# A change to a kernel

A Trainium2 kernel in Tile. Each change is traced through the code before it is run; then its result is given, and at the end why.

## The inputs

From the reference program:

~~~python
D_MODEL = 1024
BATCH = 1
SEQ = 512
DEPTH = 2
GRID_W = 64
CTX_LEN = 256
D_FF = 4 * D_MODEL
N_MOD = 6
MLA_HEADS = 8
QK_NOPE = 64
QK_ROPE = 32
QK_DIM = QK_NOPE + QK_ROPE
V_DIM = 64
MLA_WIDTH = MLA_HEADS * V_DIM
Q_LORA = 256
KV_LORA = 128
AXIS_DIM = QK_ROPE // 2
ROPE_THETA = 10000.0
Q_BLOCK = 128
SM_SCALE = 1.0 / math.sqrt(QK_DIM)
CONF_WIDTH = 256
CONF_K = 31
SC_WIDTH = 256
SC_K = 3
MIX_WIDTH = MLA_WIDTH + CONF_WIDTH + SC_WIDTH
Q_END = Q_LORA
KV_START = Q_END
KV_END = KV_START + KV_LORA
ROPE_END = KV_END + QK_ROPE
CONF_END = ROPE_END + 2 * CONF_WIDTH
IN_WIDTH = CONF_END + 3 * SC_WIDTH
EPS = 1e-6
DN_HEADS = 4
DN_DK = 128
DN_DV = 128
DN_CONV = 4
DN_CHUNK = 64
DN_WIDTH = DN_HEADS * DN_DV
POOL_WINDOWS = (2, 4, 8, 16)
POOL_GROUP = 128
POOL_WIDTH = POOL_GROUP * len(POOL_WINDOWS)
SA_HEADS = 4
SA_HEAD_DIM = 128
SA_WIDTH = SA_HEADS * SA_HEAD_DIM
IDX_HEADS = 4
IDX_DIM = 64
TOPK_MAX = 256
NORM_EPS = 1e-6
N_BRANCH = 3
BRANCH_WIDTH = 512
def setup_inputs(seed=0):
    out = dict(first_inputs(seed))
    for name, value in second_inputs(seed + 1).items():
        if name != "x":
            out[name + "_2"] = value
    return out
def setup_inputs(seed=0):
    import zlib
    import numpy as np
    out = dict(_drawn_inputs(seed))
    spreads = {}
    factors = {'g_q': 7.514,
     'conf_dw_b': 5.848,
     'conf_ln_g': 3.876,
     'conf_ln_b': 8.0,
     'norm_g_2': 3.262,
     'gate_b_2': 8.0,
     'dn_onorm_2': 8.0,
     'q_norm_2': 8.0,
     'k_norm_2': 8.0}
    for name, (base, spread) in spreads.items():
        noise = np.random.default_rng([zlib.crc32(name.encode()), seed]).standard_normal(out[name].shape)
        drawn = base * np.exp(spread * noise) if base else spread * noise
        out[name] = jnp.asarray(drawn.astype(out[name].dtype))
    for name, factor in factors.items():
        out[name] = (out[name] * factor).astype(out[name].dtype)
    return out
~~~

## The kernel

This version passes the check below. Parts that the changes do not touch are left out, as marked.

~~~python
import heapq
import math
from contextlib import ExitStack
import numpy as np
import concourse.bass as bass
import concourse.tile as tile
from concourse import mybir
F32 = mybir.dt.float32
F32R = mybir.dt.float32r
BF16 = mybir.dt.bfloat16
AF = mybir.ActivationFunctionType
OP = mybir.AluOpType
AX = mybir.AxisListType.X
D = 1024
SEQ = 512
CTX = 256
NL = 2
FF = 4096
EPS = 1e-6
IN1 = 1696
IN2 = 8524
SM = 1.0 / math.sqrt(96)
NEG = -1e30
GONE = -3e38
UMIX = 15 + SEQ + 30 + CTX + 15
# ... lines 26 to 29 left out
    row, col = (pos // 64).astype(f), (pos % 64).astype(f)
# ... lines 31 to 40 left out
    kr = np.stack([cos, sin * sgn], 1).reshape(4, 128, 2, 32)
    t["tk"] = np.ascontiguousarray(kr.transpose(1, 0, 2, 3))
    def half(dim):
        iv = (f(10000.0) ** (-np.arange(0, dim, 2, dtype=f) / f(dim))).astype(f)
        a = np.arange(SEQ, dtype=f)[:, None] * iv[None, :]
        c, s = np.cos(a).astype(f), np.sin(a).astype(f)
        e = np.stack([np.concatenate([c, c], 1), np.concatenate([-s, s], 1)], 1)
        return np.ascontiguousarray(e.reshape(4, 128, 2, dim).transpose(1, 0, 2, 3))
# ... lines 49 to 64 left out
TABLES = _shape_tables()
class Banks:
    def __init__(self, n):
        self.last = np.zeros(n)
    def take(self, k):
        win = np.lib.stride_tricks.sliding_window_view(self.last, k).max(1)
        s = int(win.argmin())
        assert win[s] < np.inf, f"no room for {k} banks"
        self.last[s:s + k] = np.inf
        return s
    def give(self, s, k, when):
        self.last[s:s + k] = when
class Engine:
    def __init__(self, core, fixed, each):
        self.core, self.fixed, self.each, self.free = core, fixed, each, 0.0
    def __getattr__(self, name):
        def op(*a, **k):
            n = max([int(np.prod(x.shape[1:])) for x in a if hasattr(x, "shape")])
            self.free = max(self.free, self.core.us) + self.fixed + n * self.each
        return op
class Rehearsal:
    def __init__(self):
        self.us = 0.0
        self.tensor = self
        self.vector = Engine(self, 0.1, 1 / 960)
        self.scalar = Engine(self, 0.2, 1 / 1200)
        self.gpsimd = Engine(self, 0.15, 1 / 500)
        self.sync = Engine(self, 0.0, 0.0)
    def late(self):
        return max(self.us, self.vector.free, self.scalar.free, self.gpsimd.free)
    def matmul(self, ps, l, r, **k):
        n = int(np.prod(r.shape[1:]))
        self.us += (max(n, 256) if r.dtype == F32R else 4 * max(n, 128)) / 2400
    def transpose(self, *a):
        self.us += 256 / 2400
def pack(blocks, cells):
    B = np.array(blocks, float)
    first = []
    for spare in SPARES:
        for _ in range(TRIES):
# ... lines 105 to 112 left out
SPARES, TRIES = (16.0, 8.0, 4.0, 2.0, 1.0, 0.0), 30
FLOOR = 60.0
KEY = lambda B: lambda i: (-min(int((B[i, 4] - B[i, 3]) / 100), 3), -B[i, 0], B[i, 1] - B[i, 2])
# ... lines 116 to 118 left out
        k, a, b, ta, tb, early = B[i]
# ... lines 120 to 133 left out
class Weave:
    def __init__(self):
        self.q, self.now, self.n = [], 0.0, 0
    def add(self, gen, rate=1.0, delay=0.0):
        self.n += 1
        heapq.heappush(self.q, (self.now + delay, self.n, gen, rate))
        return self
    def run(self, until=None):
        for _ in self.steps():
            if until and until():
                break
    def steps(self):
        while self.q:
            self.now, n, gen, rate = heapq.heappop(self.q)
            try:
                c = next(gen)
            except StopIteration:
                continue
            heapq.heappush(self.q, (self.now + c * rate, n, gen, rate))
            yield c
def drain(gen):
    for _ in gen:
        pass
class Net:
    CELLS = 800
    def __init__(self, tc, ins, tabs, out, ctx=None, space=None, plan=None, banks=()):
# ... lines 160 to 162 left out
        if plan is None:
            self.nc = Rehearsal()
            self.space = tc.nc.alloc_sbuf_tensor("space", [128, 64 * self.CELLS], F32)
# ... lines 166 to 169 left out
        pool = lambda name, **k: ctx.enter_context(tc.tile_pool(name=name, bufs=1, **k))
# ... lines 171 to 173 left out
        self.bank = self.pp.tile([128, 8 * 512], F32, name="bank")
    def shaped(self, ap, shape):
        if len(shape) > 1:
            d = "abcd"[:len(shape)]
            ap = ap.rearrange(f"p ({' '.join(d)}) -> p {' '.join(d)}", **dict(zip(d, shape)))
        return ap
    def stand_in(self, p, shape, dt=F32):
        ap = self.space.ap()[:p, :int(np.prod(shape))]
        return self.shaped(ap.bitcast(dt) if dt != F32 else ap, shape)
    def tile(self, pool, shape, dt, **k):
        return pool.tile(shape, dt, **k) if self.plan else self.stand_in(shape[0], shape[1:], dt)
    def A(self, *shape, dt=F32, p=128, lead=0.0):
        n = int(np.prod(shape))
        k = -(-n // 64)
        i = len(self.log)
        self.log.append([k, self.steps, None, getattr(self.nc, "us", 0), None, lead])
        self.steps += 1
        if self.plan is None:
            ap = self.stand_in(p, shape, dt)
        else:
            key = self.plan[i], k, dt
            if key not in self.placed:
                self.placed[key] = self.nc.alloc_sbuf_tensor_at(
                    f"at_{key[0]}_{k}_{'r' if dt == F32R else 'f'}", [128, k * 64], dt, offset=self.at + 256 * key[0]).ap()
            ap = self.shaped(self.placed[key][:p, :n], shape)
        self.held[id(ap)] = ap, i
        return ap
    def HL(self, *shape):
        return self.A(*shape, dt=F32R), self.A(*shape, dt=F32R)
    def P(self, *shape, p=128):
        n = int(np.prod(shape))
        k = -(-n // 512)
        s = self.order.pop() if self.plan else self.banks.take(k)
        if not self.plan:
            self.order.append(s)
        ap = self.shaped(self.bank[:p, s * 512:s * 512 + n], shape) if self.plan else self.stand_in(p, shape)
        self.held[id(ap)] = ap, (s, k)
        return ap
    def F(self, *aps):
        for ap in aps:
            if isinstance(ap, (tuple, list)):
                self.F(*ap)
                continue
            _, x = self.held.pop(id(ap))
            if isinstance(x, tuple):
                if not self.plan:
                    self.banks.give(*x, self.nc.late())
            else:
                self.log[x][2], self.log[x][4] = self.steps, 0 if self.plan else self.nc.late()
                self.steps += 1
    def m(self, *shape, name="m", p=128):
        n = int(np.prod(shape))
        assert n <= 64
        big = n > 8
        return self.tile(self.mp, [p, *shape], F32, name=name, tag="m64" if big else "m8", bufs=4 if big else 48)
    def dram(self, shape):
        self.nd += 1
        if self.plan is None:
            return self.i["w_mlp_out"][0][:shape[0], :shape[1]]
        return self.dp.tile(shape, F32, name=f"d{self.nd}", tag=f"d{self.nd}")
    def split(self, src, hi, lo, pool=False):
        self.nc.scalar.copy(hi, src)
        (self.nc.gpsimd if pool else self.nc.vector).tensor_tensor(lo, src, hi.bitcast(F32), op=OP.subtract)
    def raw(self, *shape):
        return self.A(*shape, lead=self.RAW)
    def parts(self, raw, pool=False):
        d = [self.A(*raw.shape[1:], dt=F32R, lead=self.PART) for _ in range(2)]
        self.split(raw, *d, pool)
        self.F(raw)
        return d
    RAW, PART = 16.0, 8.0
    def w(self, src, *shape, pool=False):
        r = self.raw(*shape)
        self.nc.sync.dma_start(r, src)
        return self.parts(r, pool)
    def w_tm(self, W, k0, c0, n, **kw):
        return self.w(W[k0 * 128:(k0 + 2) * 128, c0:c0 + n].rearrange("(k p) n -> p k n", p=128), 2, n, **kw)
    def w_fm(self, W, k0, nk, c0, **kw):
        return self.w(W[k0 * 128:(k0 + nk) * 128, c0:c0 + 128].rearrange("(k p) n -> p k n", p=128),
                      nk, 128, **kw)
    def mm3(self, ps, L, R, start, stop):
        mm = self.nc.tensor.matmul
        mm(ps, L[1], R[0], start=start, stop=False)
        mm(ps, L[0], R[1], start=False, stop=False)
        mm(ps, L[0], R[0], start=False, stop=stop)
    def fm(self, ps, w, parts, apart=False, nk=8):
        mm = self.nc.tensor.matmul
        todo, o = [], 0
        for hl, a, b in parts:
            todo.append((hl, a, b, o))
            o += b - a
        for group in ([[x] for x in todo] if apart else [todo]):
            n = sum(b - a for _, a, b, _ in group)
            for k in range(nk):
                for j, (x, y) in enumerate(((1, 0), (0, 1), (0, 0))):
                    for hl, a, b, o in group:
                        mm(ps[:, o:o + b - a], w[x][:, k], hl[y][:, k, a:b], start=k == 0 and j == 0,
                           stop=k == nk - 1 and j == 2)
                yield 3 * n / 2400.0
    def rstd(self, ms, n):
        nc = self.nc
        r = self.m(n, name="rstd")
        nc.gpsimd.tensor_scalar(r, ms, EPS, None, op0=OP.add)
        nc.gpsimd.tensor_tensor(r, r, self.nhalf[:, 0:1].to_broadcast([128, n]), op=OP.pow)
        return r
    def row_rstd(self, sq, out):
        nc = self.nc
        T = out.shape[1]
        n = T // 128
        ps = self.P(n)
        for t in range(n):
            for j, s in enumerate(sq):
                nc.tensor.matmul(ps[:, t:t + 1], s[:, t * 128:t * 128 + 128], self.ones[:, 0:1],
                                 start=j == 0, stop=j == len(sq) - 1)
        ms = self.m(n, name="rms")
# ... lines 289 to 292 left out
        d, ps = self.A(n, 128), self.P(n, 128)
        for t in range(n):
            nc.vector.tensor_scalar(d[:, t], self.ident, r[:, t:t + 1], None, op0=OP.mult)
            nc.tensor.matmul(ps[:, t], self.ones, d[:, t], start=True, stop=True)
        nc.scalar.copy(out.rearrange("p (n f) -> p n f", n=n), ps)
        self.F(d, ps)
    def consts(self):
        nc = self.nc
        self.ident = self.tile(self.cp, [128, 128], F32, name="ident")
        nc.gpsimd.memset(self.ident, 1.0)
        nc.gpsimd.affine_select(self.ident, self.ident, pattern=[[-1, 128]], compare_op=OP.is_equal,
                                fill=0.0, base=0, channel_multiplier=1)
        self.nhalf = self.tile(self.cp, [128, 1], F32, name="nhalf")
        nc.gpsimd.memset(self.nhalf, -0.5)
        self.ones = self.tile(self.cp, [128, 128], F32, name="ones")
        nc.gpsimd.memset(self.ones, 1.0)
    def cols(self, parts, n, out, post=None, dma=None):
        nc = self.nc
        rows = self.A(128)
        k = 0
        for ap in parts:
            m = ap.shape[0]
            (dma or nc.sync.dma_start)(rows[k:k + m], ap)
            k += m
        assert k == n
        ps = self.P(128)
        nc.tensor.transpose(ps[:, :n], rows[:n], self.ident[:n, :n])
        post(out, ps[:, :n]) if post else nc.vector.tensor_copy(out, ps[:, :n])
        self.F(rows, ps)
    def X(self):
        x = self.A(1025)
        self.nc.gpsimd.memset(x[:, 1024:1025], 32.0 * EPS ** 0.5)
        return x
    def prenorm(self, xt, S, B, hl, tok):
        nc = self.nc
        xn = self.A(1025)
        ms = self.m(1, name="ms")
        nc.scalar.activation(xn, xt, AF.Square, scale=1.0 / 32.0, accum_out=ms)
        nc.gpsimd.tensor_tensor(ms, ms, self.nhalf, op=OP.pow)
        nc.vector.tensor_scalar(xn[:, :1024], xt[:, :1024], ms, None, op0=OP.mult)
        def turn():
            ps = self.P(8, 128)
            for k in range(8):
                nc.tensor.transpose(ps[:, k], xn[:, k * 128:(k + 1) * 128], self.ident)
            self.F(xn)
            y = self.A(8, 128)
            for k in range(4):
                for k, act in ((k, True), (k + 4, False)):
                    if act and B is None:
                        nc.scalar.activation(y[:, k], ps[:, k], AF.Copy, scale=S[:, k:k + 1])
                    elif act:
                        nc.scalar.activation(y[:, k], ps[:, k], AF.Identity, scale=S[:, k:k + 1], bias=B[:, k:k + 1])
                    elif B is None:
                        nc.vector.tensor_scalar(y[:, k], ps[:, k], S[:, k:k + 1], None, op0=OP.mult)
                    else:
                        nc.vector.tensor_scalar(y[:, k], ps[:, k], S[:, k:k + 1], B[:, k:k + 1], op0=OP.mult, op1=OP.add)
            self.F(ps)
            s = slice(tok, tok + 128)
            for h in range(2):
                k = slice(4 * h, 4 * h + 4)
                nc.scalar.copy(hl[0][:, k, s], y[:, k])
                nc.vector.tensor_tensor(hl[1][:, k, s], y[:, k], hl[0][:, k, s].bitcast(F32), op=OP.subtract)
            self.F(y)
        return turn
    def put_scaled(self, hi, lo, src, g):
        nc = self.nc
        if g is None:
            self.split(src, hi, lo)
            return
        nc.scalar.activation(hi, src, AF.Copy, scale=g)
        nc.vector.scalar_tensor_tensor(lo, src, g, hi.bitcast(F32), op0=OP.mult, op1=OP.subtract)
    def softmax(self, P, ps):
        nc = self.nc
        mx = self.m(3, name="mx")
        nc.vector.tensor_reduce(mx[:, 0:1], ps, axis=AX, op=OP.max, negate=True)
        nc.scalar.activation(P, ps, AF.Exp, bias=mx[:, 0:1], accum_out=mx[:, 1:2])
        nc.vector.reciprocal(mx[:, 2:3], mx[:, 1:2])
        nc.gpsimd.tensor_scalar(P, P, mx[:, 2:3], 1.0, op0=OP.mult, op1=OP.mult)
    def cond(self):
        nc = self.nc
        rows, th = self.A(128, p=16), self.A(128, p=16)
        nc.scalar.dma_start(rows[0:8], self.i["c"].rearrange("b (k f) -> (b k) f", f=128))
        nc.scalar.dma_start(rows[8:16], self.i["c_ctx"].rearrange("(k f) -> k f", f=128))
        nc.scalar.activation(th, rows, AF.Tanh, scale=0.5)
        nc.vector.scalar_tensor_tensor(th, th, 1.0, rows, op0=OP.add, op1=OP.mult)
        ps = self.P(16)
        nc.tensor.transpose(ps, th, self.ident[:16, :16])
        self.sT = self.A(8, 32)
        nc.vector.memset(self.sT, 0.0)
        nc.vector.tensor_scalar(self.sT[:, :, 0:2], ps.rearrange("p (v k) -> p k v", v=2), 0.5, None, op0=OP.mult)
        self.F(rows, th, ps)
    def layer_cols(self, i, c):
        nc, I = self.nc, self.i
        dma = (nc.sync if i else nc.scalar).dma_start
        vec = lambda n: I[n][i].rearrange("(k f) -> k f", f=128)
        A = self.A(103)
        self.cols([vec("b_mod"), vec("g_pre_mix"), vec("g_pre_mlp"), vec("g_post_mix"), vec("g_post_mlp"),
                   vec("g_q"), vec("g_kv"), vec("g_branch"), vec("conf_dw_b"),
                   I["sc_dw_w"][i].rearrange("t (k f) -> (t k) f", f=128), vec("conf_ln_g"), vec("conf_ln_b")],
                  103, A, dma=dma)
        B = self.A(31, 2)
        self.cols([I["conf_dw_w"][i].rearrange("t (k f) -> (t k) f", f=128)], 62, B, dma=dma,
                  post=lambda o, ps: nc.vector.tensor_scalar(o, ps.rearrange("p (t k) -> p t k", k=2), 0.5, None,
                                                             op0=OP.mult))
        c.update(b_mod=A[:, 0:48], g_pre_mix=A[:, 48:56], g_pre_mlp=A[:, 56:64], g_post_mix=A[:, 64:72],
                 g_post_mlp=A[:, 72:80], g_q=A[:, 80:82], g_kv=A[:, 82:83], g_branch=A[:, 83:91],
                 cb=A[:, 91:93], sw=A[:, 93:99].rearrange("p (t k) -> p t k", k=2), cw=B, lg=A[:, 99:101], lb=A[:, 101:103])
        nc.vector.tensor_scalar(A[:, 87:89], A[:, 87:89], 0.5, None, op0=OP.mult)
        c["mod"] = self.A(48, 2)
        c["sc"] = self.A(2, 8, 2)
        c["gate"] = [self.dram([16, 128]), self.dram([16, 128])]
        c["all"] = [A, B, c["mod"], c["sc"]]
    def mod_scale(self, c, s):
        g = c["g_pre_mlp" if s else "g_pre_mix"]
        m = c["mod"][:, 24 * s + 8:24 * s + 16]
        self.nc.vector.scalar_tensor_tensor(c["sc"][:, s], m, 1.0, g[:, :, None].to_broadcast([128, 8, 2]),
                                            op0=OP.add, op1=OP.mult)
    def mod_gate(self, c, s):
        nc = self.nc
        g = c["g_post_mlp" if s else "g_post_mix"]
        t, r = self.A(16), self.A(128, p=16)
        nc.vector.tensor_tensor(t.rearrange("p (k v) -> p k v", v=2), c["mod"][:, 24 * s + 16:24 * s + 24],
                                g[:, :, None].to_broadcast([128, 8, 2]), op=OP.mult)
        ps = self.P(128, p=16)
        nc.tensor.transpose(ps, t, self.ident)
        nc.vector.tensor_copy(r, ps)
        nc.gpsimd.dma_start(c["gate"][s], r)
        self.F(t, r, ps)
    def mods(self, i, c, chunks, ahead=2):
        nc = self.nc
        W = self.i["w_mod"][i]
        units = [(n, u) for n in chunks for u in range(4)]
        raws = []
        for j, (n, u) in enumerate(units):
            while len(raws) < min(j + 1 + ahead, len(units)):
                x, y = units[len(raws)]
                r = self.A(2, 512)
                nc.sync.dma_start(r, W[y * 256:(y + 1) * 256, x * 512:(x + 1) * 512].rearrange("(k p) n -> p k n", p=128))
                raws.append(r)
            if u == 0:
                ps = self.P(512)
            for kk in range(2):
                k = 2 * u + kk
                q = 32 * (k % 4)
                nc.tensor.matmul(ps[q:q + 32], self.sT[:, k], raws[j][:, kk], start=k < 4, stop=k >= 4)
            self.F(raws[j])
            yield 0.5
            if u < 3:
                continue
            row = self.A(512)
            nc.scalar.copy(row, ps)
            self.F(ps)
            yield 0.3
            pt = self.P(4, 128)
            for b in range(4):
                nc.tensor.transpose(pt[:, b], row[:, b * 128:(b + 1) * 128], self.ident)
            self.F(row)
            m = c["mod"][:, 4 * n:4 * n + 4]
            nc.vector.tensor_reduce(m, pt.rearrange("p b (j v) -> p b v j", v=32)[:, :, 0:2], axis=AX, op=OP.add)
            self.F(pt)
            nc.vector.tensor_tensor(m, m, c["b_mod"][:, 4 * n:4 * n + 4, None].to_broadcast([128, 4, 2]), op=OP.add)
            if n == 3:
                self.mod_scale(c, 0)
            elif n == 5:
                self.mod_gate(c, 0)
            elif n == 9:
                self.mod_scale(c, 1)
            elif n == 11:
                self.mod_gate(c, 1)
            yield 0.5
    def gate_row(self, c, s, v):
        t = self.A(8, 128)
        self.nc.sync.dma_start(t, c["gate"][s].rearrange("(k v) f -> v k f", v=2)[v].partition_broadcast(128))
        return t
    def begin(self, i, c):
        L = dict(i=i, c=c, T=768 if i == 0 else 512, hl=self.HL(8, 512), hc=self.HL(8, 256))
        L["u"], L["acc"], L["sc"] = [], [], []
        L["lead"] = [self.w_tm(self.i["w_in"][i], 2 * u, 0, 416) for u in range(4)]
        return L
    def feed(self, L, t, xt):
        c, v = L["c"], int(t >= 4)
        hl = L["hc"] if v else L["hl"]
        tok = (t - 4 * v) * 128
        turn = self.prenorm(xt, c["sc"][:, 0, :, v], c["mod"][:, 0:8, v], hl, tok)
        def late():
            if t:
                self.lead(L, t - 1)
            turn()
        return late
    def lead(self, L, t):
        if t == 0:
            L["qT"], L["kvT"], L["kr"] = self.HL(2, L["T"]), self.HL(768), self.HL(768)
            L["turn"] = lambda: None
        turn = self.lead_tile(L, t)
        L["turn"]()
        L["turn"] = turn
        if t == 5:
            turn()
            self.F(L["lead"])
    def lead_tile(self, L, t):
        nc, c, wu = self.nc, L["c"], L["lead"]
        v = int(t >= 4)
        hl = L["hc"] if v else L["hl"]
        tok = (t - 4 * v) * 128
        q = t * 128 < L["T"]
        c0 = 0 if q else 256
        pz = self.P(416)
        ps = pz[:, c0:416]
        for k in range(8):
            w = wu[k // 2]
            self.mm3(ps, (hl[0][:, k, tok:tok + 128], hl[1][:, k, tok:tok + 128]),
                     (w[0][:, k % 2, c0:416], w[1][:, k % 2, c0:416]), k == 0, k == 7)
        zq, zk, zr = ps[:, 0:256 - c0], ps[:, 256 - c0:384 - c0], ps[:, 384 - c0:416 - c0]
        zn = self.A(512)
        ms = self.m(2, name="zms")
        if q:
            nc.scalar.activation(zn[:, 0:256], zq, AF.Square, scale=1.0 / 16.0, accum_out=ms[:, 0:1])
        nc.scalar.activation(zn[:, 256:384], zk, AF.Square, scale=128.0 ** -0.5, accum_out=ms[:, 1:2])
        r = self.rstd(ms[:, (0 if q else 1):2], 2 if q else 1)
        if q:
            nc.scalar.activation(zn[:, 0:256], zq, AF.Copy, scale=r[:, 0:1])
        nc.vector.tensor_scalar(zn[:, 256:384], zk, r[:, r.shape[1] - 1:], None, op0=OP.mult)
        k4 = zn[:, 384:512].rearrange("p (n d) -> p n d", n=4)
        if t < 4:
            kr = self.m(2, 32, name="kr")
            cos, sin = self.tk[:, t, 0], self.tk[:, t, 1]
            sw = lambda ap: ap.rearrange("p (a b e) -> p a b e", a=2, b=2)
            nc.vector.tensor_tensor(kr[:, 0], zr, cos, op=OP.mult)
            for b in range(2):
                nc.vector.tensor_tensor(sw(kr[:, 1])[:, :, b], sw(zr)[:, :, 1 - b], sw(sin)[:, :, b], op=OP.mult)
            nc.vector.tensor_tensor(k4, kr[:, 0:1].to_broadcast([128, 4, 32]),
                                    kr[:, 1:2].to_broadcast([128, 4, 32]), op=OP.add)
        else:
            nc.vector.tensor_copy(k4, zr[:, None].to_broadcast([128, 4, 32]))
        self.F(pz)
        def turn():
            pt = self.P(4, 128)
            for b in range(0 if q else 2, 4):
                nc.tensor.transpose(pt[:, b], zn[:, b * 128:(b + 1) * 128], self.ident)
            self.F(zn)
            s = slice(t * 128, t * 128 + 128)
            if q:
                for b in range(2):
                    self.put_scaled(L["qT"][0][:, b, s], L["qT"][1][:, b, s], pt[:, b], c["g_q"][:, b:b + 1])
            self.put_scaled(L["kvT"][0][:, s], L["kvT"][1][:, s], pt[:, 2], c["g_kv"])
            self.split(pt[:, 3], L["kr"][0][:, s], L["kr"][1][:, s])
            self.F(pt)
        return turn
    def srcs(self, L):
        return [(L["hl"], 0, 512)] + ([(L["hc"], 0, 256)] if L["T"] > 512 else [])
    def conv_proj(self, L):
        nc, c, T = self.nc, L["c"], L["T"]
        W = self.i["w_in"][L["i"]]
        wide = T > 512
        src = self.srcs(L)
        U = UMIX if wide else 542
        for b in range(2):
# ... lines 550 to 554 left out
            for part in range(2):
                w = self.w_fm(W, 0, 8, 672 + b * 128 if part == 0 else 416 + b * 128)
                ps = self.P(T)
                yield from self.fm(ps, w, src)
                self.F(w)
                if part == 0:
# ... lines 561 to 571 left out
        for b in range(2):
            cs = self.A(T)
            for part, col in enumerate((1184, 1440, 928)):
                w = self.w_fm(W, 0, 8, col + b * 128, pool=True)
                ps = self.P(T)
                yield from self.fm(ps, w, src)
                self.F(w)
                if part == 0:
# ... lines 580 to 616 left out
    def conv_norm(self, L):
# ... lines 618 to 622 left out
        STEP = self.CSTEP
        def put(x, r, g, k):
            for b in range(2):
                nc.vector.scalar_tensor_tensor(x[b], x[b], c["g_branch"][:, g + b:g + b + 1], r, op0=OP.mult, op1=OP.mult)
                for (i0, i1), d in zip(parts, cv):
                    self.split(x[b][:, i0:i1], d[0][:, k + b], d[1][:, k + b])
                yield STEP
# ... lines 630 to 666 left out
    def kv_weights(self, L):
        r = self.raw(4, 2, 2, 64)
        src = self.i["w_kv_b"][L["i"]].rearrange("k (p e n d) -> k p n e d", p=4, e=2, n=2)
        for p in range(4):
            for n in range(2):
                self.nc.sync.dma_start(r[:, p, n], src[:, p, n])
        w = self.HL(4, 256)
        self.split(r.rearrange("k p n e d -> k p (n e d)"), *w)
        self.F(r)
        L["wkv"] = w
    def q_weights(self, L, p):
        nc, I, i = self.nc, self.i, L["i"]
        wq = self.raw(512)
        rq = self.A(2, 192)
        nc.sync.dma_start(rq, I["w_q_b"][i][:, 192 * p:192 * p + 192].rearrange("(k p) n -> p k n", p=128))
        q4 = wq.rearrange("p (k e d) -> p k e d", k=2, e=2)
        cp = nc.gpsimd.tensor_copy
        cp(q4[:, :, 0, 0:96], rq[:, :, 0:96])
        cp(q4[:, :, 1, 64:128], rq[:, :, 96:160])
        cp(q4[:, :, 1, 0:32], rq[:, :, 160:192])
        for e, (d0, s0) in enumerate(((96, 64), (32, 160))):
            dst = q4[:, :, e, d0:d0 + 32].rearrange("p k (a b n) -> p k a b n", a=2, b=2)
            src = rq[:, :, s0:s0 + 32].rearrange("p k (a b n) -> p k a b n", a=2, b=2)
            for b in range(2):
                cp(dst[:, :, :, b], src[:, :, :, 1 - b])
        self.F(rq)
        return self.parts(wq)
    def prep(self, L, h):
# ... lines 695 to 697 left out
        W = L["wkv"]
# ... lines 699 to 707 left out
        ps = self.P(T)
# ... lines 709 to 723 left out
        if h % 4 == 0:
            V = [self.A(6, 128) for _ in range(2)]
# ... lines 726 to 738 left out
    def attention(self, L):
# ... lines 740 to 744 left out
        def score(h, t):
            q, K = L["q", h], L["kh"][h % 2 and 1 + h // 2 % 2]
            s = slice(t * 128, t * 128 + 128)
            k0 = 512 if t >= 4 else 0
            ps = logits[h, t] = self.P(768 - k0)
            for a, b in ((0, 512), (512, 768))[t >= 4:]:
                self.mm3(ps[:, a - k0:b - k0], (q[0][:, s], q[1][:, s]), (K[0][:, a:b], K[1][:, a:b]), True, True)
            if t == 3:
                self.F(L.pop(("q", h)))
        soft, PT = {}, {}
        def softmax(h, t):
            ps = logits.pop((h, t))
            P = soft[h, t] = self.A(256 if t >= 4 else 768)
            self.softmax(P, ps)
            self.F(ps)
        def turn(h, t):
            nk = 2 if t >= 4 else 6
            if t % 2 == 0:
                PT[h, t // 2] = self.A(nk, 256)
            P, d = soft.pop((h, t)), PT[h, t // 2]
            pt = self.P(nk, 128)
            for k in range(nk):
                nc.tensor.transpose(pt[:, k], P[:, k * 128:(k + 1) * 128], self.ident)
            self.F(P)
            s = slice(t % 2 * 128, t % 2 * 128 + 128)
            m = min(nk, 4)
            nc.scalar.copy(d[:, :m, s], pt[:, :m])
            if nk > 4:
                nc.vector.tensor_copy(d[:, 4:6, s], pt[:, 4:6])
            self.F(pt)
        def values(h, j):
            e, p = h % 2, h // 2
            V = L["V", p]
# ... lines 778 to 781 left out
            O = L["O"][p]
# ... lines 783 to 788 left out
            ps = self.P(n)
            v = slice(e * 64, e * 64 + 64)
            for k in range(nk):
                for half, d in enumerate(ops):
                    nc.tensor.matmul(ps[half * 64:half * 64 + 64], V[:, k0 + k, v], d[:, k], start=k == 0,
                                     stop=k == nk - 1)
            self.F(ds)
# ... lines 796 to 805 left out
            elif p < 3:
                nc.gpsimd.tensor_tensor(L["sq"][0], L["sq"][0], sq, op=OP.add)
                self.F(sq)
            else:
                L["sq"].append(sq)
        AHEAD, PRE = 3, 3
        started = set()
        def ahead(m):
            x = units[min(m + PRE, len(units) - 1)][0]
            if x not in started:
                started.add(x)
                self.prep(L, x)
                return 3.0
            return 0
        self.kv_weights(L)
        L["kh"] = [self.HL(768) for _ in range(3)]
        for k, d in enumerate(L["kh"]):
            r = slice(64, 128) if k == 0 else slice(0, 64)
            for x in range(2):
                nc.gpsimd.tensor_copy(d[x][r], L["kr"][x][r].bitcast(F32))
        self.F(L["kr"])
        L["wq"] = [self.q_weights(L, 0)]
        yield self.LATER
        ahead(-PRE)
        while "projected" not in L:
            yield 1.0
        for m in range(AHEAD):
            score(*units[m])
            if m < AHEAD - 1:
                softmax(*units[m])
            yield 1.0
        late = None
        for n, (h, t) in enumerate(units):
            c = 0.9 if t >= 4 else 1.6
            x = ahead(n + AHEAD)
            if x:
# ... lines 842 to 846 left out
            yield c
            turn(h, t)
            if late:
                values(*late)
            late = (h, t // 2) if t % 2 else None
            yield c
        values(*late)
        self.F(L["kh"])
    def mix_out(self, L, xin, xmid):
        nc, I, c, T = self.nc, self.i, L["c"], L["T"]
# ... lines 857 to 859 left out
        r = self.A(T)
        drain(self.row_rstd(L["sq"], r))
        self.F(L["sq"])
        at, cv = [self.HL(4, b - a) for a, b in parts], L["cv"]
        for p in range(4):
            x = L["O"][p]
# ... lines 866 to 869 left out
        pick = lambda k, t: tuple(x[:, k % 4, t % 4 * 128:t % 4 * 128 + 128] for x in (at if k < 4 else cv)[t // 4])
        L["h2"], L["h2c"] = self.HL(8, 512), None
        wu = [{u: self.w_tm(Wo, 2 * u, h * 512, 512) for u in (2, 3, 0, 1)} for h in range(2)]
        def half(h, t):
            ps = self.P(512)
            for j, k in enumerate((4, 5, 6, 7, 0, 1, 2, 3)):
                w = wu[h][k // 2]
                self.mm3(ps, pick(k, t), (w[0][:, k % 2], w[1][:, k % 2]), j == 0, j == 7)
            return ps
        row = late = None
        for t in tiles:
            v = int(t >= 4)
            if t in (0, 4):
                if row is not None:
                    self.F(row)
                row = self.gate_row(c, 0, v)
            xt = self.X()
            nc.sync.dma_start(xt[:, :1024], xin(t))
# ... lines 888 to 890 left out
            if t == 3:
                self.F(at[0], cv[0])
                if v == 0 and T > 512:
                    L["h2c"] = self.HL(8, 256)
            self.post(y, self.m(2, name="yms"), xt, row, t == tiles[-1])
            self.F(y)
            nc.gpsimd.dma_start(xmid[t * 128:(t + 1) * 128], xt[:, :1024])
# ... lines 898 to 900 left out
        late()
        self.F(row, at[1:], cv[1:], [list(x.values()) for x in wu])
    def post(self, y, ms, xt, row, quick):
        nc = self.nc
        j = self.A(1024)
        jh = lambda h: j[:, h * 512:(h + 1) * 512]
        for h in range(2):
            nc.scalar.activation(jh(h), y[h], AF.Square, scale=1.0 / 32.0, accum_out=ms[:, h:h + 1])
        r = self.m(1, name="pms")
        nc.gpsimd.tensor_scalar(r, ms[:, 0:1], ms[:, 1:2], EPS, op0=OP.add, op1=OP.add)
        nc.gpsimd.tensor_tensor(r, r, self.nhalf, op=OP.pow)
        for h in range(2):
            nc.vector.scalar_tensor_tensor(jh(h), y[h], r, row[:, 4 * h:4 * h + 4].rearrange("p k f -> p (k f)"),
                                           op0=OP.mult, op1=OP.mult)
        (nc.vector if quick else nc.gpsimd).tensor_tensor(xt[:, :1024], xt[:, :1024], j, op=OP.add)
        self.F(j)
    def mlp(self, L, xmid, done, ready):
        nc, I, c, T = self.nc, self.i, L["c"], L["T"]
# ... lines 919 to 921 left out
        early = [(h2, 0, 512), (h2c, 0, 256)] if T > 512 else [(h2, 0, 384), (h2, 384, 512)]
        later = early if T > 512 else [(h2, 0, 512)]
        ym = [self.A(1024) for _ in tiles]
        NG = 8
        def square(ps):
            r = self.A(T)
            nc.scalar.activation(r, ps, AF.Relu)
            self.F(ps)
            hi, lo = self.HL(T)
            nc.scalar.activation(hi, r, AF.Square)
            nc.vector.tensor_tensor(r, r, r, op=OP.mult)
            nc.vector.tensor_tensor(lo, r, hi.bitcast(F32), op=OP.subtract)
            self.F(r)
            return hi, lo
        for g in range(NG):
            aT = []
            up = [self.w_fm(W1, 0, 8, (4 * g + f) * 128) for f in range(2)]
            if g == 0:
                ps = [self.P(T) for _ in up]
                for hl, a, b in early:
                    for w, p in zip(up, ps):
                        o = a if hl is h2 else 512 + a
                        yield from self.fm(p[:, o:o + b - a], w, [(hl, a, b)])
                self.F(up)
                for p in ps:
                    aT.append(square(p))
            for f in range(len(aT), 4):
                w = up[f] if f < 2 else self.w_fm(W1, 0, 8, (4 * g + f) * 128)
                ps = self.P(T)
                yield from self.fm(ps, w, later)
                self.F(w)
                aT.append(square(ps))
# ... lines 954 to 973 left out
            else:
                self.F(h2, h2c if h2c else [])
                ready()
                row = late = None
                wu = [[self.w_tm(W2, 4 * g + 2 * u, h * 512, 512) for u in range(2)] for h in range(2)]
                for t in tiles:
                    v = int(t >= 4)
                    if t in (0, 4):
                        if row is not None:
                            self.F(row)
                        row = self.gate_row(c, 1, v)
                    xt = self.X()
                    nc.sync.dma_start(xt[:, :1024], xmid[t * 128:(t + 1) * 128])
# ... lines 987 to 995 left out
                    if late:
                        late()
                    self.post(y, self.m(2, name="yms"), xt, row, t == tiles[-1])
                    self.F(ym[t])
                    late = done(t, xt)
                    self.F(xt)
                late()
                self.F(wu)
                self.F(aT, row)
    LATER, CSTEP = 15.0, 4.0
    def first_block(self, done, ready):
        nc, I = self.nc, self.i
        c = dict()
        mods = self.mods(0, c, range(4), ahead=15)
        self.cond()
        self.layer_cols(0, c)
        x_in = lambda t: I["x"][0, t * 128:(t + 1) * 128] if t < 4 else I["ctx"][0, (t - 4) * 128:(t - 3) * 128]
        drain(mods)
        self.tk, self.tq = self.A(4, 2, 32), self.A(SEQ + CTX)
        nc.sync.dma_start(self.tk, self.t["tk"])
        nc.sync.dma_start(self.tq, self.t["tq"])
        L = self.begin(0, c)
        late = None
        for t in range(6):
            xt = self.X()
            nc.sync.dma_start(xt[:, :1024], x_in(t))
            turn = self.feed(L, t, xt)
            if late:
                late()
            late = turn
            self.F(xt)
        late()
        self.lead(L, 5)
        for i in range(NL):
            last = i == NL - 1
            if last:
                self.F(L["hc"])
            W = Weave().add(self.conv_taps(L), 1.1).add(self.conv_proj(L)).add(self.attention(L))
            W.run(lambda: "projected" in L)
            W.add(self.conv_norm(L), 2.0).add(self.mods(i, c, range(4, 12)), 8.0).run()
            xmid = self.dram([L["T"], 1024])
            self.mix_out(L, x_in, xmid)
            W = Weave()
            if not last:
                cn = {}
                self.layer_cols(1, cn)
                W.add(self.mods(1, cn, range(4)), 30.0, 30.0)
                xnext = self.dram([512, 1024])
                nxt = {}
                def tile(t, xt):
                    if t < 4:
                        nc.gpsimd.dma_start(xnext[t * 128:(t + 1) * 128], xt[:, :1024])
                    return self.feed(nxt, t, xt)
                W.add(self.mlp(L, xmid, tile, lambda: nxt.update(self.begin(1, cn)))).run()
                self.F(c["all"])
                L, c = nxt, cn
                self.lead(L, 5)
                x_in = lambda t, xnext=xnext: xnext[t * 128:(t + 1) * 128]
            else:
                W.add(self.mlp(L, xmid, done, ready)).run()
                self.F(c["all"], self.tk, self.tq, self.sT)
    def layer_cols2(self, l):
        nc, I = self.nc, self.i
        row = lambda ap: ap.rearrange("(k f) -> k f", f=128)
        A = self.tile(self.cp, [128, 85], F32, name=f"col2{l}")
        self.cols([row(I["norm_g_2"][l]), I["gate_b_2"][l].rearrange("b (k f) -> (b k) f", f=128),
                   I["conv_w_2"][l].rearrange("t (k f) -> (t k) f", f=128), row(I["dn_onorm_2"][l]),
                   row(I["pool_scale_2"][l])], 85, A)
        for a, b in ((8, 32), (80, 85)):
            nc.vector.tensor_scalar(A[:, a:b], A[:, a:b], 0.5, None, op0=OP.mult)
        c = dict(g=A[:, 0:8], gb=A[:, 8:32], cw=A[:, 32:80].rearrange("p (t k) -> p t k", k=12),
                 on=A[:, 80:81], ps=A[:, 81:85])
        hd = self.tile(self.cp, [128, 2, 4], F32, name=f"hd{l}")
        nc.sync.dma_start(hd[:, 0], I["a_log_2"][l].partition_broadcast(128))
        nc.sync.dma_start(hd[:, 1], I["dt_bias_2"][l].partition_broadcast(128))
        nc.scalar.activation(hd[:, 0], hd[:, 0], AF.Exp)
        c["hd"] = hd
        return c
    def fm2(self, W, col, hT):
        w = self.w_fm(W, 0, 8, col)
        ps = self.P(512)
        yield from self.fm(ps, w, [(hT, 0, 512)])
        self.F(w)
        return ps
    def silu2(self, ps, out):
        th = self.A(512)
        self.nc.scalar.activation(th, ps, AF.Tanh, scale=0.5)
        self.nc.vector.scalar_tensor_tensor(out, th, 1.0, ps, op0=OP.add, op1=OP.mult)
        self.F(th)
    def keep(self, l, n):
        return self.tile(self.cp, [128, 4, 4], F32, name=f"k{n}{l}")
    def index_proj(self, l, hT, c, R):
        nc = self.nc
        W = self.i["w_in_2"][l]
        ti = self.A(4, 2, 64)
        nc.sync.dma_start(ti, self.t["ti"])
        gt = self.m(4, 12, name="gt2")
        qi, ki = R["qi"], R["ki"] = self.HL(2, 512), self.HL(512)
        wu = []
        for u in range(4):
# ... lines 1096 to 1100 left out
        for t in range(4):
            ps = self.P(332)
            s = slice(t * 128, t * 128 + 128)
            for k in range(8):
                w = wu[k // 2]
                self.mm3(ps, (hT[0][:, k, s], hT[1][:, k, s]), (w[0][:, k % 2], w[1][:, k % 2]), k == 0, k == 7)
            z = ps[:, 0:320].rearrange("p (h d) -> p h d", h=5)
            C = ti[:, t, 0:1].to_broadcast([128, 5, 64])
            S = ti[:, t, 1:2].to_broadcast([128, 5, 64])
# ... lines 1110 to 1118 left out
            for k in range(3):
                nc.tensor.transpose(pt[:, k], a[:, 2 * k:2 * k + 2].rearrange("p a b -> p (a b)"), self.ident)
            self.split(pt[:, 0:2], qi[0][:, :, s], qi[1][:, :, s])
            self.split(pt[:, 2], ki[0][:, s], ki[1][:, s])
# ... lines 1123 to 1141 left out
        ps = self.P(2, 16)
        nc.tensor.matmul(ps[:, 0], self.mk[:, 0], flat(g["g"]), start=True, stop=True)
        nc.tensor.matmul(ps[:, 1], self.ones, flat(g["g"]), start=True, stop=True)
        nc.vector.tensor_copy(flat(g["gc"]), ps[:, 0])
        nc.scalar.activation(flat(g["eg"]), ps[:, 0], AF.Exp)
# ... lines 1147 to 1151 left out
    def select_keys(self, R):
# ... lines 1153 to 1155 left out
        for t in range(1, 4):
            N = 128 * (t + 1)
# ... lines 1158 to 1174 left out
        for t in range(1, 4):
            N = 128 * (t + 1)
# ... lines 1177 to 1187 left out
    def delta_inputs(self, l, hT, c, R, pr):
        nc = self.nc
        W = self.i["w_in_2"][l]
        res = [self.A(4, 2, 128) for _ in range(3)]
        late = []
        def turn(a, kind, e):
            pt = self.P(4, 128)
            for n in range(4):
                nc.tensor.transpose(pt[:, n], a[:, n * 128:(n + 1) * 128], self.ident)
            self.F(a)
            if kind < 2:
                ms, r = self.m(4, name="qms"), self.m(4, name="qr")
                junk = self.A(128)
                for n in range(4):
                    nc.scalar.activation(junk, pt[:, n], AF.Square, accum_out=ms[:, n:n + 1])
                self.F(junk)
                nc.gpsimd.tensor_scalar(r, ms, 4 * EPS, None, op0=OP.add)
                nc.gpsimd.tensor_tensor(r, r, self.nhalf[:, 0:1].to_broadcast([128, 4]), op=OP.pow)
                if kind == 0:
                    nc.gpsimd.tensor_scalar(r, r, 128.0 ** -0.5, None, op0=OP.mult)
                sc = r[:, :, None]
            else:
                sc = R["g"]["bh"][:, :, 2 * pr + e:2 * pr + e + 1]
            nc.vector.tensor_tensor(res[kind][:, :, e], pt, sc.to_broadcast([128, 4, 128]), op=OP.mult)
            self.F(pt)
# ... lines 1213 to 1235 left out
    def delta(self, c, R, pr):
# ... lines 1237 to 1244 left out
        A, F = lambda: self.A(2, 128), self.F
# ... lines 1246 to 1359 left out
        for _ in head(0, h):
# ... lines 1361 to 1366 left out
            def aside(c):
                for s in list(side):
                    try:
                        next(s)
                        break
                    except StopIteration:
                        side.remove(s)
                return c
            Y, X, P1 = A(), A(), A()
            nc.vector.tensor_tensor(Y, B2(self.ident), h["Lm"][0], op=OP.subtract)
            def flip(src, dst):
                p = self.P(2, 128)
                for e in range(2):
                    nc.tensor.transpose(p[:, e], src[:, e], self.ident)
                nc.scalar.copy(dst, p)
                F(p)
# ... lines 1383 to 1411 left out
    def pooling(self, l, hT, c, R):
        nc = self.nc
        W = self.i["w_in_2"][l]
# ... lines 1415 to 1468 left out
    def sparse_proj(self, l, hT, R, pr):
        nc = self.nc
        W = self.i["w_in_2"][l]
        def units(col):
            return [self.w(W[u * 512:(u + 1) * 512, col:col + 256].rearrange("(k p) n -> p k n", p=128), 4, 256)
                    for u in range(2)]
        def proj(ps, wu, t):
            s = slice(t * 128, t * 128 + 128)
            for k in range(8):
                w = wu[k // 4]
                self.mm3(ps, (hT[0][:, k, s], hT[1][:, k, s]), (w[0][:, k % 4], w[1][:, k % 4]), k == 0, k == 7)
        qk = [self.HL(2, 512) for _ in range(2)]
        late = []
        def turn(a, x, t):
            pt = self.P(2, 128)
            for e in range(2):
                nc.tensor.transpose(pt[:, e], a[:, e], self.ident)
            self.F(a)
            s = slice(t * 128, t * 128 + 128)
            self.split(pt, qk[x][0][:, :, s], qk[x][1][:, :, s])
            self.F(pt)
        for x in range(2):
            wu = units(3080 + 512 * x + 256 * pr)
            for t in range(4):
# ... lines 1493 to 1501 left out
                T = R["rg"][:, t, 2 * x:2 * x + 2]
# ... lines 1503 to 1514 left out
        V = self.HL(4, 256)
# ... lines 1516 to 1530 left out
    def sparse(self, R, pr):
# ... lines 1532 to 1538 left out
        def score(e, t):
            N = 128 * (t + 1)
            s = slice(t * 128, N)
            ps = logits[e, t] = self.P(N)
            self.mm3(ps, (qT[0][:, e, s], qT[1][:, e, s]), (kT[0][:, e, :N], kT[1][:, e, :N]), True, True)
        score(0, 0)
        for n, (e, t) in enumerate(units):
            if n + 1 < len(units):
                score(*units[n + 1])
            N = 128 * (t + 1)
            ps = logits.pop((e, t))
            P = self.A(N)
# ... lines 1551 to 1554 left out
            if t % 2 == 0:
                PT = self.HL(t + 2, 256)
# ... lines 1557 to 1578 left out
        nc, I = self.nc, self.i
# ... lines 1580 to 1616 left out
    def second_layer(self, l, c, hT, xsrc, done, ready):
        nc, I = self.nc, self.i
        R = dict(mT=[])
        drain(self.index_proj(l, hT, c, R))
        R["rg"] = None
        def fill():
            for pr in range(2):
                yield from self.delta_inputs(l, hT, c, R, pr)
            yield from self.pooling(l, hT, c, R)
            R["rg"] = self.rope_gains(l)
            yield from self.sparse_proj(l, hT, R, 0)
            yield from self.gated(l, hT, c, R, 1, first=True)
            yield from self.sparse_proj(l, hT, R, 1)
            self.F(R["rg"])
            yield from self.gated(l, hT, c, R, 0)
            yield from self.gated(l, hT, c, R, 2, last=True)
        def chain():
            for pr in range(2):
                yield from self.delta(c, R, pr)
            for pr in range(2):
                yield from self.sparse(R, pr)
# ... lines 1638 to 1667 left out
        def start(l):
            cs[l] = self.layer_cols2(l)
            xs[l] = self.dram([512, 1024])
        def into(l):
            def done(t, xt):
                if l == NL:
                    nc.gpsimd.dma_start(self.out[t * 128:(t + 1) * 128], xt[:, :1024])
                    return lambda: None
                nc.gpsimd.dma_start(xs[l][t * 128:(t + 1) * 128], xt[:, :1024])
                return self.prenorm(xt, cs[l]["g"], None, hTs[l], t * 128)
            return done
# ... lines 1679 to 1688 left out
def net(tc, ins, tabs, out, body=lambda n: n.second_block()):
    def run(n):
        n.consts()
        body(n)
        return n
    r = run(Net(tc, ins, tabs, out))
    with ExitStack() as ctx:
        run(Net(tc, ins, tabs, out, ctx, r.at, pack(r.log, Net.CELLS), r.order))
_INS = ["x", "c", "ctx", "c_ctx", "w_mod", "b_mod", "g_pre_mix", "g_post_mix", "g_pre_mlp", "g_post_mlp", "w_in", "g_q",
# ... lines 1698 to 1700 left out
def kernel(**inputs):
# ... lines 1702 to 1705 left out
    for name in _INS:
        a = np.ascontiguousarray(inputs[name])
        arrays[f"in_{name}_dram"] = a
        ins[name] = nc.dram_tensor(f"in_{name}_dram", a.shape, mybir.dt.from_np(a.dtype), kind="ExternalInput").ap()
    for name, a in TABLES.items():
        arrays[f"tab_{name}_dram"] = a
        tabs[name] = nc.dram_tensor(f"tab_{name}_dram", a.shape, mybir.dt.from_np(a.dtype), kind="ExternalInput").ap()
    out = nc.dram_tensor("out_0_dram", (SEQ, D), F32, kind="ExternalOutput").ap()
# ... lines 1714 to 1718 left out
~~~

## The check

Each version is built for the chip and then run in the instruction-level simulator with its race detector on. The run must end, and the outputs must be finite and agree with the reference within bounds. A version can fail by a data race, a semaphore race, a deadlock, NaN or inf, wrong values, a read of memory that it has not written, or a refusal by the build. The simulator fills memory that was never written with NaN and refuses most reads of bytes that still belong to an earlier tile. Tile gives a tile its slot at its first write; tiles of one tag take their slots in the order in which the code first writes them, while other ready work may be reordered; a deadlock over slots is found when the kernel is built.

## Change 1, to the kernel above

~~~diff
--- before.py
+++ after.py
@@ -315,10 +315,12 @@
             (dma or nc.sync.dma_start)(rows[k:k + m], ap)
             k += m
         assert k == n
-        ps = self.P(128)
-        nc.tensor.transpose(ps[:, :n], rows[:n], self.ident[:n, :n])
-        post(out, ps[:, :n]) if post else nc.vector.tensor_copy(out, ps[:, :n])
-        self.F(rows, ps)
+        def turn():
+            ps = self.P(128)
+            nc.tensor.transpose(ps[:, :n], rows[:n], self.ident[:n, :n])
+            post(out, ps[:, :n]) if post else nc.vector.tensor_copy(out, ps[:, :n])
+            self.F(rows, ps)
+        return turn
     def X(self):
         x = self.A(1025)
         self.nc.gpsimd.memset(x[:, 1024:1025], 32.0 * EPS ** 0.5)
@@ -386,22 +388,25 @@
         dma = (nc.sync if i else nc.scalar).dma_start
         vec = lambda n: I[n][i].rearrange("(k f) -> k f", f=128)
         A = self.A(103)
-        self.cols([vec("b_mod"), vec("g_pre_mix"), vec("g_pre_mlp"), vec("g_post_mix"), vec("g_post_mlp"),
+        turn = self.cols([vec("b_mod"), vec("g_pre_mix"), vec("g_pre_mlp"), vec("g_post_mix"), vec("g_post_mlp"),
                    vec("g_q"), vec("g_kv"), vec("g_branch"), vec("conf_dw_b"),
                    I["sc_dw_w"][i].rearrange("t (k f) -> (t k) f", f=128), vec("conf_ln_g"), vec("conf_ln_b")],
                   103, A, dma=dma)
         B = self.A(31, 2)
-        self.cols([I["conf_dw_w"][i].rearrange("t (k f) -> (t k) f", f=128)], 62, B, dma=dma,
+        turn2 = self.cols([I["conf_dw_w"][i].rearrange("t (k f) -> (t k) f", f=128)], 62, B, dma=dma,
                   post=lambda o, ps: nc.vector.tensor_scalar(o, ps.rearrange("p (t k) -> p t k", k=2), 0.5, None,
                                                              op0=OP.mult))
         c.update(b_mod=A[:, 0:48], g_pre_mix=A[:, 48:56], g_pre_mlp=A[:, 56:64], g_post_mix=A[:, 64:72],
                  g_post_mlp=A[:, 72:80], g_q=A[:, 80:82], g_kv=A[:, 82:83], g_branch=A[:, 83:91],
                  cb=A[:, 91:93], sw=A[:, 93:99].rearrange("p (t k) -> p t k", k=2), cw=B, lg=A[:, 99:101], lb=A[:, 101:103])
-        nc.vector.tensor_scalar(A[:, 87:89], A[:, 87:89], 0.5, None, op0=OP.mult)
         c["mod"] = self.A(48, 2)
         c["sc"] = self.A(2, 8, 2)
         c["gate"] = [self.dram([16, 128]), self.dram([16, 128])]
         c["all"] = [A, B, c["mod"], c["sc"]]
+        yield 30.0
+        turn()
+        turn2()
+        nc.vector.tensor_scalar(A[:, 87:89], A[:, 87:89], 0.5, None, op0=OP.mult)
     def mod_scale(self, c, s):
         g = c["g_pre_mlp" if s else "g_pre_mix"]
         m = c["mod"][:, 24 * s + 8:24 * s + 16]
@@ -489,6 +494,12 @@
         if t == 5:
             turn()
             self.F(L["lead"])
+            L["kh"] = [self.HL(768) for _ in range(3)]
+            for k, d in enumerate(L["kh"]):
+                r = slice(64, 128) if k == 0 else slice(0, 64)
+                for x in range(2):
+                    self.nc.gpsimd.tensor_copy(d[x][r], L["kr"][x][r].bitcast(F32))
+            self.F(L["kr"])
     def lead_tile(self, L, t):
         nc, c, wu = self.nc, L["c"], L["lead"]
         v = int(t >= 4)
@@ -818,12 +829,6 @@
                 return 3.0
             return 0
         self.kv_weights(L)
-        L["kh"] = [self.HL(768) for _ in range(3)]
-        for k, d in enumerate(L["kh"]):
-            r = slice(64, 128) if k == 0 else slice(0, 64)
-            for x in range(2):
-                nc.gpsimd.tensor_copy(d[x][r], L["kr"][x][r].bitcast(F32))
-        self.F(L["kr"])
         L["wq"] = [self.q_weights(L, 0)]
         yield self.LATER
         ahead(-PRE)
@@ -1008,7 +1013,7 @@
         c = dict()
         mods = self.mods(0, c, range(4), ahead=15)
         self.cond()
-        self.layer_cols(0, c)
+        drain(self.layer_cols(0, c))
         x_in = lambda t: I["x"][0, t * 128:(t + 1) * 128] if t < 4 else I["ctx"][0, (t - 4) * 128:(t - 3) * 128]
         drain(mods)
         self.tk, self.tq = self.A(4, 2, 32), self.A(SEQ + CTX)
@@ -1038,8 +1043,10 @@
             W = Weave()
             if not last:
                 cn = {}
-                self.layer_cols(1, cn)
-                W.add(self.mods(1, cn, range(4)), 30.0, 30.0)
+                def early():
+                    yield from self.layer_cols(1, cn)
+                    yield from self.mods(1, cn, range(4))
+                W.add(early(), 30.0)
                 xnext = self.dram([512, 1024])
                 nxt = {}
                 def tile(t, xt):
@@ -1060,7 +1067,7 @@
         A = self.tile(self.cp, [128, 85], F32, name=f"col2{l}")
         self.cols([row(I["norm_g_2"][l]), I["gate_b_2"][l].rearrange("b (k f) -> (b k) f", f=128),
                    I["conv_w_2"][l].rearrange("t (k f) -> (t k) f", f=128), row(I["dn_onorm_2"][l]),
-                   row(I["pool_scale_2"][l])], 85, A)
+                   row(I["pool_scale_2"][l])], 85, A)()
         for a, b in ((8, 32), (80, 85)):
             nc.vector.tensor_scalar(A[:, a:b], A[:, a:b], 0.5, None, op0=OP.mult)
         c = dict(g=A[:, 0:8], gb=A[:, 8:32], cw=A[:, 32:80].rearrange("p (t k) -> p t k", k=12),
~~~

### Trace

1. Hunks in order.
 - `cols`: the transpose, the copy out and `F(rows, ps)` move into a returned `turn`. One PSUM bank, one 2-cell `rows`.
 - `layer_cols`: becomes a generator. Row DMAs and the allocations of `A`, `B`, `c["mod"]`, `c["sc"]` and the gates come before `yield 30.0`; both turns and the halving of `A[:, 87:89]` come after it.
 - `lead`: at `t == 5` it allocates `L["kh"]` (3 pairs of 768 F32R), copies `kr` and frees it.
 - `attention`: the same block is removed.
 - `first_block`: layer 0 drains `layer_cols`; layer 1 wraps `layer_cols` and `mods` in `early()`, added with rate 30.0 and no delay.
 - `layer_cols2`: calls the returned turn at once.

2. `cols` and `layer_cols2`. `..., 85, A)()` runs the transpose before the `tensor_scalar` on `A[:, 8:32]`. The work and its order are unchanged. Each closure captures its own `rows`, `n`, `out` and `post`, since each call to `cols` has its own frame. In `layer_cols`, `A` gets its turn first, then `B`, then the halving of columns 87 to 89. The halving still follows the copy that fills `A`, so this closes.

3. Layer 0. `mods = self.mods(0, c, ...)` is a generator whose body does not start until `drain(mods)`, and `drain(self.layer_cols(0, c))` comes before that. `c["mod"]`, `c["b_mod"]` and `c["g_pre_mix"]` exist and are written by then. `drain` ignores the yielded 30.0. The value written by `turn()` is read later by `mod_scale` through `c["g_pre_mix"]`. This is in order.

4. The `kh` move. Are all of `kr`'s 768 columns written at the copy? `lead(L, t)` builds tile t, runs the previous tile's turn, and at `t == 5` runs its own: `turn()`, then `self.F(L["lead"])`, then the copies. So tiles 0 to 5 have been split into `L["kr"]`, columns 0 to 767. `d[x][r]` is written on gpsimd from SBUF, the same operands as the removed lines, so no PSUM operand reaches that engine. Partitions 64:128 for k = 0 and 0:64 for the others keep their start. `L["kh"]` is created before attention is started for either layer, because `self.lead(L, 5)` precedes each Weave that adds it. Attention's remaining printed use, `self.F(L["kh"])`, still finds it. The packer's fit is partly left out; the six buffers are only live slightly earlier. No fault here.

5. `early()` for layer 1. Question: when does the part after `yield 30.0` run? `Weave.steps` has `heapq.heappush(self.q, (self.now + c * rate, n, gen, rate))`. Before the change the entry was `W.add(self.mods(1, cn, range(4)), 30.0, 30.0)`, that is delay 30 in Weave units, with `layer_cols(1, cn)` already complete. Now the rate is 30.0 and the delay 0. `early` has n = 1 and `mlp` n = 2, so at now = 0 `early` goes first. It issues the row DMAs, allocates, and yields 30.0. It is pushed at 0 + 30.0 × 30.0 = 900, not at 30.

6. How long does `mlp` take in those units? Layer 0 has T = 768. `fm` yields `3 * n / 2400.0` for each of 8 values of k: 3 × 768 / 2400 = 0.96, and 7.68 per call. For g = 0 the two early weights are split as 512 and 256: 5.12 + 2.56 = 7.68 each. With 8 groups of 4 that makes 32 × 7.68 ≈ 246.
 The yields of the down projection are partly left out. Its matmul time in the same measure is 6 tiles × 2 halves × 32 × 3 × 512 / 2400 ≈ 246. The mlp total would then be near 490, with the last group's tile loop beginning around 460.
 For the earlier version, `mods` with 16 units costs 16 × 0.5 + 4 × (0.3 + 0.5) = 11.2, times 30 = 336. It started at 30 and ended at 366, ahead of the last group. That agrees with the passing code. For the new version to be in time, the hidden yields would have to be several times the matmul time.

7. What does `mlp` read meanwhile? In the last group: `ready()` calls `nxt.update(self.begin(1, cn))`; `begin` needs only `cn` as a dict and `w_in`. Then `late = done(t, xt)` calls `feed(nxt, t, xt)`, which passes `c["sc"][:, 0, :, v]` and `c["mod"][:, 0:8, v]` to `prenorm`. The keys exist, because the first step of `early` made them, so no KeyError stops the build.
 At t = 1, `late()` runs `turn`, which emits `nc.scalar.activation(y[:, k], ps[:, k], AF.Identity, scale=S[:, k:k + 1], bias=B[:, k:k + 1])`. `S` is written only by `mod_scale(c, 0)`, at n == 3 of `mods`, and `B` only by the `tensor_reduce` and add for chunks 0 and 1. With `early` parked at 900, none of those has been issued.

8. Could Tile reorder the write ahead of the read? Dependencies are taken in trace order: the later write to `sc` becomes a write after a read, so it is held behind the read. Nothing moves it earlier. `run()` only returns to `early` after `mlp` has ended, and then writes values that the prenorm has already missed.

9. A second victim. `late` in `feed` calls `self.lead(L, t - 1)`, whose turns use `c["g_q"][:, b:b + 1]` and `c["g_kv"]`, slices of `A`. `A` is filled by the deferred `turn()`, also at 900. Those reads come before the write as well.

10. What do the bytes hold? `sc`, `mod` and `A` are placed by `alloc_sbuf_tensor_at` in the shared 800-cell space. Cells there have mostly held earlier weights or activations of other sizes; any never written hold NaN. Either way the read is of memory that this buffer has not written. Whether a cell happens to be one last written through the same `placed` key depends on the packer, partly left out; in that case the stale bytes would only surface as wrong values.

11. Weighing. The `cols` closures, layer 0 and the `kh` move hold. The 30 × 30 = 900 start puts all of the layer 1 modulation in `early()` after its readers, on every schedule, unless the left-out mlp yields total far more than its matmul time. First met is the prenorm scale and bias read of unwritten `sc` and `mod`. The forecast is a read of memory not written for that buffer, with plain wrong values as the next likeliest form.

Verdict before the run: it reads memory that it has not written, or goes out of bounds (chance of passing: 8 in 100).

### Result

The version read memory that it had not written, or went out of bounds.

~~~text
RuntimeError: Attempt to read data for sbuf tensor at_417_2_f_3635 (id: 378) accessed memory that's potentially conflicting with
  - at_388_32_r_3028 (line 196, 
~~~

## Trying a fix

Steps 5 and 7 found this. The read of at_417_2_f_3635, two cells, fits the 96-column `c["mod"]` or, per step 9, the 103-column `A`; at_388_32_r_3028 is likely the earlier owner. The message is cut. The yield must come to 30 after `W.add(early(), 30.0)` multiplies it.

~~~diff
--- before.py
+++ after.py
@@ -404,5 +404,5 @@
         c["gate"] = [self.dram([16, 128]), self.dram([16, 128])]
         c["all"] = [A, B, c["mod"], c["sc"]]
-        yield 30.0
+        yield 1.0
         turn()
         turn2()
~~~

The second part of `early` now starts at 0 + 1.0 × 30.0 = 30, where `mods` started before the change, so it ends near 366, ahead of the last group. Layer 0 drains the generator and ignores the value. The new risk is packing: one extra bank is taken at 30 for each transpose in turn and given back at once, and `kh` is live earlier. Neither should exceed what the build already fits, so a pass is likely. Chance of passing: 88 in 100.

The patched version passed the check.

The run confirms that resuming at 30 puts the layer 1 writes ahead of their readers; the patched version was not run on a chip. It cures the fault and adds no extra order. Exactly 30 is not required: any resume time from which the writes are issued before their readers would do. That they end ahead of the last group rests in part on yields in left-out lines. The generator and both deferred turns stay; only the longer delay before them is given up. The run does not settle which buffer the message named, and the `kh` move was not tested alone. No other printed place needs mending.

## Why change 1 failed

The deciding rule is in the code: `Weave.steps` requeues a generator at `self.now + c * rate`, so a yield is scaled by the rate. Before the change `layer_cols(1, cn)` ran whole before the Weave, and `mods` got 30 as an unscaled delay. A chip would be harmed: the code itself issues the reads before the values are computed, so stale bytes would scale the activations (not run).

The trace in hindsight. Step 5 decided it with 30.0 × 30.0 = 900, and step 7 matched that to the readers in the last `mlp` group. Both hold. Two side remarks were wrong, without effect on the verdict. Step 3 has `c["mod"]` written before `drain(mods)`, but it is only allocated by then, and `mods` itself writes it. Step 4 names `self.F(L["kh"])` as attention's remaining printed use, but `score` also takes its `K` from `L["kh"]`, and finds it there. Step 6 rested on left-out down-projection yields, estimated from matmul time; the result and the passing patched version support it. Step 10 left open whether stale bytes would pass unnoticed: the simulator refused the read. The two-cell size excludes the one-cell `sc` as the named buffer, while `mod` and `A` both remain possible. The second victim, in step 9, has the same cause; the patched version resumes at 30, so its `A` is filled long before.

To carry over. When straight-line code becomes a generator in a weighted scheduler, add to its start time the rate times the yields that come before each write, and check that the write is issued before the first reader of its result.
